# A change to a kernel

A Trainium2 kernel in Tile for eight cores. Each change is traced through the code before it is run; then its result is given, and at the end why.

## The inputs

From the reference program:

~~~python
D_MODEL = 2048
BATCH = 1
SEQ = 256
DEPTH = 2
N_A_LAYERS = DEPTH // 2
N_B_LAYERS = DEPTH - N_A_LAYERS
SSM_EXPAND = 2
D_INNER = SSM_EXPAND * D_MODEL
SSM_HEAD_DIM = 64
SSM_HEADS = D_INNER // SSM_HEAD_DIM
SSM_GROUPS = 8
SSM_HEADS_PER_GROUP = SSM_HEADS // SSM_GROUPS
SSM_STATE = 128
CONV_K = 4
SSD_CHUNK = 256
CONV_DIM = D_INNER + 2 * SSM_GROUPS * SSM_STATE
A_IN_DIM = D_INNER + CONV_DIM + SSM_HEADS
GNORM_GROUPS = SSM_GROUPS
ATT_HEADS = 16
ATT_HEAD_DIM = D_MODEL // ATT_HEADS
ATT_WIDTH = ATT_HEADS * ATT_HEAD_DIM
B_IN_DIM = 2 * ATT_WIDTH
KV_DIM = 2 * ATT_WIDTH
MOBA_BLOCK = 256
MOBA_TOPK = 3
Q_CHUNK = 32
ROPE_THETA = 10000.0
EPS = 1e-5
kernel_name = "yoco_mamba2_moba_hybrid"
_drawn_inputs = setup_float32
def setup_float32(seed: int = 0) -> dict:
    key = jax.random.key(0)
    ks = jax.random.split(key, 20)
    f32 = jnp.float32
    def nrm(k, shape, scale):
        return jax.random.normal(k, shape, f32) * scale
    def gain(k, shape):
        return 1.0 + 0.01 * jax.random.normal(k, shape, f32)
    dt = jnp.exp(jax.random.uniform(ks[5], (N_A_LAYERS, SSM_HEADS), f32)
                 * (math.log(0.1) - math.log(0.001)) + math.log(0.001))
    dt_bias = dt + jnp.log(-jnp.expm1(-dt))
    return {
        "x": jax.random.normal(ks[0], (BATCH, SEQ, D_MODEL), f32),
        "a_norm_g": gain(ks[1], (N_A_LAYERS, D_MODEL)),
        "a_w_in": nrm(ks[2], (N_A_LAYERS, D_MODEL, A_IN_DIM), D_MODEL ** -0.5),
        "a_conv_w": nrm(ks[3], (N_A_LAYERS, CONV_K, CONV_DIM), CONV_K ** -0.5),
        "a_conv_b": nrm(ks[4], (N_A_LAYERS, CONV_DIM), 0.01),
        "a_dt_bias": dt_bias,
        "a_A_log": jnp.log(jax.random.uniform(ks[6], (N_A_LAYERS, SSM_HEADS), f32, 1.0, 16.0)),
        "a_D": 1.0 + 0.1 * jax.random.normal(ks[7], (N_A_LAYERS, SSM_HEADS), f32),
        "a_gnorm_g": gain(ks[8], (N_A_LAYERS, D_INNER)),
        "a_w_out": nrm(ks[9], (N_A_LAYERS, D_INNER, D_MODEL), D_INNER ** -0.5),
        "kv_norm_g": gain(ks[10], (D_MODEL,)),
        "w_kv": nrm(ks[11], (D_MODEL, KV_DIM), D_MODEL ** -0.5),
        "b_norm_g": gain(ks[12], (N_B_LAYERS, D_MODEL)),
        "b_w_in": nrm(ks[13], (N_B_LAYERS, D_MODEL, B_IN_DIM), D_MODEL ** -0.5),
        "b_w_out": nrm(ks[14], (N_B_LAYERS, ATT_WIDTH, D_MODEL), ATT_WIDTH ** -0.5),
        "final_norm_g": gain(ks[15], (D_MODEL,)),
    }
def setup_float32(seed=0):
    import zlib
    import numpy as np
    out = dict(_drawn_inputs(seed))
    spreads = {}
    factors = {'a_norm_g': 5.022,
     'a_conv_b': 5.757,
     'a_gnorm_g': 7.993,
     'kv_norm_g': 8.0,
     'b_norm_g': 8.0,
     'final_norm_g': 166.176,
     'a_D': 12.813}
    for name, (base, spread) in spreads.items():
        noise = np.random.default_rng([zlib.crc32(name.encode()), seed]).standard_normal(out[name].shape)
        drawn = base * np.exp(spread * noise) if base else spread * noise
        out[name] = __import__('jax').numpy.asarray(drawn.astype(out[name].dtype))
    for name, factor in factors.items():
        out[name] = (out[name] * factor).astype(out[name].dtype)
    return out
def setup_inputs():
    return {k: jnp.asarray(v).astype(jnp.bfloat16) for k, v in setup_float32(0).items()}
~~~

## The kernel

This version passes the check below. Parts that the changes do not touch are left out, as marked.

~~~python
from contextlib import ExitStack
import numpy as np
import ml_dtypes
import concourse.bass as bass
from concourse import mybir
BF = mybir.dt.bfloat16
F = mybir.dt.float32
H = mybir.dt.float16
AL = mybir.AluOpType
AF = mybir.ActivationFunctionType
AX = mybir.AxisListType
GROUPS = [list(range(8))]
EPS = 1e-5
def input_shard_spec():
    return {
        "a_w_out": (None, None, ("core_a", "core_b", "hbm")),
        "b_w_out": (None, None, ("core_a", "core_b", "hbm")),
        "final_norm_g": (("core_a", "core_b", "hbm"),),
        "kv_norm_g": (("core_a", "core_b", "hbm"),),
        "b_norm_g": (None, ("core_a", "core_b", "hbm")),
        "a_gnorm_g": (None, ("core_a", "core_b", "hbm")),
        "a_D": (None, ("core_a", "core_b", "hbm")),
        "a_dt_bias": (None, ("core_a", "core_b", "hbm")),
        "a_A_log": (None, ("core_a", "core_b", "hbm")),
    }
def _consts():
    ident = np.eye(128, dtype=np.float32)
# ... lines 28 to 40 left out
def kernel(tc, ins, outs):
# ... lines 42 to 48 left out
    w_in = ins["a_w_in"][0]
    ET = mybir.EngineType
    with tc.sbuf_pool(name="sb", bufs=1) as sb, \
            tc.psum_pool(name="pb", bufs=4) as pb, tc.psum_pool(name="pt", bufs=2) as pt, \
            tc.psum_pool(name="pm", bufs=2) as pm, ExitStack() as es:
        esa = es.enter_context(ExitStack())
        sa = esa.enter_context(tc.sbuf_pool(name="sa", bufs=1))
        wk = esa.enter_context(tc.sbuf_pool(name="wka", bufs=2))
        def S(name, shape, dt=BF, tag=None):
            return sb.tile(shape, dt, name=name, tag=tag or name)
        def SA(name, shape, dt=BF):
            return sa.tile(shape, dt, name=name)
        xs_in = SA("x_tok", [128, 2, 2048])
        cbt = S("cbt", [128, 512])
        mneg = S("mneg", [128, 128])
        cht = S("cht", [128, 768], H)
        idf = S("idf", [128, 128], F)
        rowa = SA("rowa", [16, 128])
        rows = SA("rows", [5, 768])
        rows2 = SA("rows2", [2, 512])
        wx = S("wx", [128, 16, 512], tag="w0")
        wz = [S("wzk%d" % i, [128, 4, 512], tag="wz%d" % i) for i in range(4)]
        wbc = S("wbc", [128, 2, 16, 128], tag="w1")
        wd = SA("wd", [128, 16, 8])
        wo = S("wo", [128, 32, 256])
        wq0 = [S("wq0%d" % i, [128, 8, 256]) for i in range(4)]
        xown = S("xown", [128, 2, 256])
        fg = S("fg", [128, 256])
        par = S("par", [128, 3, 8])
        Y = [S("Y%d" % h, [128, 8, 512], H) for h in range(2)]
        KX = [S("KX%d" % h, [128, 8, 256], H) for h in range(2)]
        QX = [S("QX%d" % h, [128, 8, 256], H) for h in range(2)]
        SS = [S("SS%d" % h, [128, 8, 1], F) for h in range(2)]
        O = [S("O%d" % h, [128, 8, 256], H) for h in range(2)]
        FN = [S("FN%d" % h, [128, 8, 129], F) for h in range(2)]
        cc = es.enter_context(tc.collective(replica_groups=GROUPS, sems=12,
                                            shared_outs=[t[:] for t in Y + KX + QX + SS + O + FN]))
        es.enter_context(tc.manual_schedule(engines={ET.PE, ET.Activation, ET.DVE, ET.SP, ET.Pool}))
        semi = [0]
        def allgather(dst, src):
            s = cc.sems[semi[0]]
            semi[0] += 1
            inc = cc.remote_dma_broadcast_einops(dst, src, remote_sem=s, repeat="R p f -> S p R f")
            cc.wait_inc(s, inc, acquire=[dst])
        XC = ((0, 640), (640, 1280), (1280, 1792), (1792, 2048))
        pidp = nc.gpsimd.partition_id()
        pid = None
        for i, (a, b) in enumerate(XC):
            if i == 2:
                pid = nc.sync.partition_id()
            nc.sync.dma_start(out=xs_in[:, :, a:b], in_=x[:, a:b].rearrange("(h p) c -> p h c", p=128))
        nc.scalar.preload_act_table_set("natural_log_exp_and_others")
        nc.scalar.dma_start(out=rowa[:], in_=ins["a_norm_g"][0].rearrange("(k c) -> k c", c=128))
        nc.sync.dma_start(out=cbt[:], in_=c_bf[:, :])
        nc.sync.dma_start(out=par[:, 0], in_=ins["a_dt_bias"][0:1, :].broadcast_to([128, 8]))
        nc.sync.dma_start(out=par[:, 1], in_=ins["a_A_log"][0:1, :].broadcast_to([128, 8]))
        nc.vector.memset(rows2[:], 0.0)
        dum = S("dum", [128, 512])
        nc.vector.memset(dum[:], 0.0)
        cw = ins["a_conv_w"][0]
        cbias = ins["a_conv_b"]
        nc.gpsimd.dma_start(out=rows[0:4, 512:768].rearrange("t (a c) -> t a c", a=2),
                            in_=cw[:, 4096:6144].rearrange("t (a g c) -> t a g c", a=2, g=8)[:, :, bass.ds(pidp, 1), :].rearrange("t a g c -> t a (g c)"))
        nc.gpsimd.dma_start(out=rows[4:5, 512:768].rearrange("t (a c) -> t a c", a=2),
                            in_=cbias[:, 4096:6144].rearrange("t (a g c) -> t a g c", a=2, g=8)[:, :, bass.ds(pidp, 1), :].rearrange("t a g c -> t a (g c)"))
        nc.gpsimd.dma_start(out=rows[0:4, 0:512], in_=cw[:, bass.ds(pidp * 512, 512)])
        nc.gpsimd.dma_start(out=rows[4:5, 0:512], in_=cbias[:, bass.ds(pidp * 512, 512)])
        def wld(dst, src):
            nc.sync.dma_start(out=dst, in_=src.rearrange("(k p) c -> p k c", p=128))
        wld(wd[:], w_in[:, bass.ds(pid * 8 + 10240, 8)])
        wld(wbc[:, 0], w_in[:, bass.ds(pid * 128 + 8192, 128)])
        wld(wbc[:, 1], w_in[:, bass.ds(pid * 128 + 9216, 128)])
        for k in range(0, 16, 4):
            wld(wx[:, k:k + 4], w_in[k * 128:k * 128 + 512, bass.ds(pid * 512 + 4096, 512)])
        for k in range(0, 16, 4):
            wld(wz[k // 4][:], w_in[k * 128:k * 128 + 512, bass.ds(pid * 512, 512)])
        nc.sync.dma_start(out=cht[:], in_=c_h[:, :])
        nc.sync.dma_start(out=idf[:], in_=c_f[:, :])
        nc.sync.dma_start(out=xown[:], in_=x[:, bass.ds(pid * 256, 256)].rearrange("(h p) c -> p h c", p=128))
        wot = ins["a_w_out"][0]
        for k in range(0, 32, 16):
            wld(wo[:, k:k + 16], wot[k * 128:k * 128 + 2048, :])
        wkv = ins["w_kv"]
        bwi = ins["b_w_in"][0]
        for i in range(2):
            wld(wq0[i][:], bwi[i * 1024:i * 1024 + 1024, bass.ds(pid * 256, 256)])
        ident = cbt[:, 0:128]
        u01 = cbt[:, 128:384]
        low = cbt[:, 384:512]
        identh = cht[:, 0:128]
        mask = cht[:, 128:256]
        cosf = [cht[:, 256:384], cht[:, 384:512]]
        sinf = [cht[:, 512:640], cht[:, 640:768]]
        ones = S("ones", [128, 1])
# ... lines 143 to 147 left out
        def warm(n):
            for _ in range(n):
                pw = pm.tile([128, 512], F, name="pw", tag="m")
                nc.tensor.matmul(pw[:], lhsT=dum[:, 0:128], rhs=dum[:], start=True, stop=True)
        warm(10)
        ga = SA("ga", [128, 16], F)
        pga = pt.tile([128, 512], BF, name="pga", tag="tr")
        nc.tensor.transpose(pga[:, 0:16], rowa[:], ident[0:16, 0:16])
        ssx = S("ssx", [128, 2, 4], F)
        for j, (a, b) in enumerate(XC):
            ja = wk.tile([128, 640], BF, name="ja", tag="ja")
            nc.scalar.activation(ja[:, 0:b - a], xs_in[:, 0, a:b], AF.Square, accum_out=ssx[:, 0, j:j + 1])
            jd = wk.tile([128, 640], BF, name="jd", tag="jd")
# ... lines 161 to 172 left out
        hT = SA("hT", [128, 16, 256], H)
        pdt = pm.tile([128, 512], F, name="pdt", tag="m")
        pbc = pt.tile([128, 2, 256], F, name="pbc", tag="tr")
        def proj_b(b, k):
            nc.tensor.matmul(pbc[:, b], lhsT=wbc[:, b, k], rhs=hT[:, k],
                             start=(k == 0 and b == 0), stop=(k == 15), skip_group_check=True)
        def proj_dtb(kk):
            for k in (2 * kk, 2 * kk + 1):
                for h in range(2):
                    nc.tensor.matmul(pdt[:, h * 8:h * 8 + 8], lhsT=hT[:, k, h * 128:(h + 1) * 128], rhs=wd[:, k],
                                     start=(k == 0 and h == 0), stop=(k == 15), skip_group_check=True)
                proj_b(0, k)
        for kk in range(8):
            ph = pb.tile([128, 2, 256], F, name="ph", tag="big")
# ... lines 187 to 205 left out
        pcv = pt.tile([128, 8, 16], BF, name="pcv", tag="tr")
# ... lines 207 to 250 left out
        def conv_dve(*tiles):
            for j, psrc in tiles:
                nc.scalar.copy(ub[:, j, 4:260], psrc)
                accs[j] = wk.tile([128, 256], H, name="cacc", tag="cacc%d" % j)
                nc.scalar.activation(accs[j][:], psrc, AF.Identity, bias=cvec[:, j, 4:5], scale=cvec[:, j, 3:4])
            for t in (2, 1, 0):
                for j, _ in tiles:
                    nacc = wk.tile([128, 256], H, name="cacc", tag="cacc%d" % j)
                    nc.vector.scalar_tensor_tensor(nacc[:], ub[:, j, 1 + t:257 + t], cvec[:, j, t:t + 1], accs[j][:], op0=AL.mult, op1=AL.add)
                    accs[j] = nacc
        def silu_dve(j):
            nc.scalar.activation(cx[:, j], accs[j][:], AF.Silu)
        def conv_pe(j, d):
            pcn = pt.tile([128, 256], F, name="pcn", tag="tr")
            for t in (3, 2, 1, 0):
                nc.tensor.matmul(pcn[:], lhsT=dcv[:, d, t], rhs=ub[:, j, 1 + t:257 + t], start=(t == 3), stop=(t == 0))
            accs[j] = pcn
        def silu_pe(j):
            nc.scalar.activation(cx[:, j], accs[j][:], AF.Silu, bias=cvec[:, j, 4:5])
        conv_dve((4, pbc[:, 0]))
        nc.scalar.copy(ub[:, 5, 4:260], pbc[:, 1])
        ed = SA("ed", [128, 8, 3, 128], H)
        mt = ed
        def decay(r):
            pd = pm.tile([128, 512], F, name="pd", tag="m")
            nc.tensor.matmul(pd[:, 0:256], lhsT=La[:, 0, r], rhs=u01, start=True, stop=False, skip_group_check=True)
            nc.tensor.matmul(pd[:, 128:256], lhsT=av[:, 1, r:r + 1].broadcast_to([128, 128]), rhs=u01[:, 0:128],
                             start=False, stop=True, skip_group_check=True)
            nc.tensor.matmul(pd[:, 256:384], lhsT=La[:, 1, r], rhs=u01[:, 0:128], start=False, stop=True, skip_group_check=True)
            nc.scalar.activation(ed[:, r].rearrange("p a b -> p (a b)"), pd[:, 0:384], AF.Exp)
        pxs = {}
        def proj_xs(j, k0, k1):
            if k0 == 0:
                pxs[j] = pb.tile([128, 256], F, name="pxs", tag="big")
            for k in range(k0, k1):
                nc.tensor.matmul(pxs[j][:], lhsT=wx[:, k, j * 128:(j + 1) * 128], rhs=hT[:, k],
                                 start=(k == 0), stop=(k == 15))
        cbx = {}
        def mixes(r):
            nc.vector.tensor_tensor(mt[:, r:r + 2], ed[:, r:r + 2], cbx["m"][:].unsqueeze(1).broadcast_to([128, 2, 3, 128]), op=AL.mult)
        py = {}
        pz = {}
        def proj_z(h, j, k0=0, k1=16):
            if j % 2 == 0 and k0 == 0:
                pz[h, j // 2] = pb.tile([128, 2, 128], F, name="pz", tag="big")
            for k in range(k0, k1):
                nc.tensor.matmul(pz[h, j // 2][:, j % 2], lhsT=wz[k // 4][:, k % 4, j * 128:(j + 1) * 128], rhs=hT[:, k, h * 128:(h + 1) * 128],
                                 start=(k == 0 and j % 2 == 0), stop=(k == 15), skip_group_check=True)
        xdt = SA("xdt", [128, 2, 8, 64], H)
        def xdt_pair(q):
            px = pt.tile([128, 2, 2, 128], H, name="px", tag="tr")
            for h in range(2):
                for i in range(2):
                    nc.tensor.transpose(px[:, h, i], cx[:, 2 * q + i, h * 128:(h + 1) * 128], identh)
            for h in range(2):
                nc.vector.tensor_tensor(xdt[:, h, 4 * q:4 * q + 4], px[:, h].rearrange("p j (i d) -> p (j i) d", i=2),
                                        dt[:, h, 4 * q:4 * q + 4].unsqueeze(2).broadcast_to([128, 4, 64]), op=AL.mult)
        def y_pair(h, q):
            blocks = [(0, 0)] if h == 0 else [(0, 1), (1, 2)]
            for i in range(2):
                j = 2 * q + i
                nc.tensor.matmul(py[h, q][:, i], lhsT=dD[:, j], rhs=cx[:, j, h * 128:(h + 1) * 128],
                                 start=(i == 0), stop=False, skip_group_check=True)
                for r in (2 * j, 2 * j + 1):
                    po = (r % 2) * 64
                    for n, (s, b) in enumerate(blocks):
                        nc.tensor.matmul(py[h, q][po:po + 64, i], lhsT=xdt[:, s, r], rhs=mt[:, r, b],
                                         start=False, stop=(n == len(blocks) - 1), skip_group_check=True)
        yg = [SA("yg%d" % h, [128, 4, 128], F) for h in range(2)]
        ygn = [SA("ygn%d" % h, [128, 4, 128], F) for h in range(2)]
        gate_sz = [[None, None], [None, None]]
        def gate_z(h, q):
            zp = pz[h, q][:]
            sz = wk.tile([128, 2, 128], H, name="sz", tag="sz%d" % q)
            nc.scalar.activation(sz[:], zp, AF.Silu)
            gate_sz[h][q] = sz
        def gate_y(h, q):
            nc.vector.tensor_tensor(yg[h][:, 2 * q:2 * q + 2], py[h, q][:], gate_sz[h][q][:], op=AL.mult)
            sq = wk.tile([128, 2, 128], BF, name="sq", tag="sq%d" % q)
            nc.scalar.activation(sq[:], yg[h][:, 2 * q:2 * q + 2], AF.Square)
            return sq
        def gate_norm(h, sqs):
            pss = pm.tile([128, 512], F, name="pss", tag="m")
            for j in range(4):
                nc.tensor.matmul(pss[:, 0:1], lhsT=sqs[j // 2][:, j % 2], rhs=ones[:], start=(j == 0), stop=(j == 3))
            ms = wk.tile([128, 1], F, name="ms", tag="ms")
            nc.vector.tensor_scalar(ms[:], pss[:, 0:1], 1.0 / 512, EPS * 2.0 ** -10, op0=AL.mult, op1=AL.add)
            rg = wk.tile([128, 1], F, name="rg", tag="rg")
            nc.gpsimd.tensor_tensor(rg[:], ms[:], nhalf[:, 0:1], op=AL.pow)
            for j in range(4):
                nc.scalar.activation(ygn[h][:, j], yg[h][:, j], AF.Copy, scale=cvec2[:, j, 0:1])
            return rg
        def gate_out(h, rg):
            prg = pm.tile([128, 512], F, name="prg", tag="m")
            nc.tensor.matmul(prg[:, 0:128], lhsT=rg[:, 0:1].broadcast_to([128, 128]), rhs=idf[:], start=True, stop=True)
            yn = wk.tile([128, 4, 128], H, name="yn", tag="yn")
            nc.vector.tensor_tensor(yn[:], ygn[h][:], prg[:, 0:128].unsqueeze(1).broadcast_to([128, 4, 128]), op=AL.mult)
            allgather(Y[h][:], yn[:].rearrange("p a b -> p (a b)"))
        for j in range(2):
            proj_xs(j, 0, 4)
        decay(0)
# ... lines 352 to 370 left out
        proj_xs(2, 4, 16)
        conv_dve((0, pxs[0][:]), (1, pxs[1][:]))
        nc.scalar.copy(ub[:, 2, 4:260], pxs[2][:])
        pcb = pm.tile([128, 512], F, name="pcb", tag="m")
        nc.tensor.matmul(pcb[:, 0:256], lhsT=cx[:, 4, 0:128], rhs=cx[:, 5], start=True, stop=True, skip_group_check=True)
        nc.tensor.matmul(pcb[:, 256:384], lhsT=cx[:, 4, 128:256], rhs=cx[:, 5, 128:256], start=False, stop=True, skip_group_check=True)
        cbm = SA("cbm", [128, 3, 128], H)
        nc.vector.tensor_tensor(cbm[:, 0], pcb[:, 0:128], mask, op=AL.mult)
        nc.vector.tensor_scalar(cbm[:, 1], pcb[:, 128:256], 2.0 ** -5, None, op0=AL.mult)
        cbx["m"] = cbm
        nc.vector.tensor_tensor(cbm[:, 2], pcb[:, 256:384], mask, op=AL.mult)
        pcv2 = pt.tile([128, 4, 16], BF, name="pcv2", tag="tr")
        for j in range(4):
            nc.tensor.transpose(pcv2[:, j, 0:2], rows2[:, j * 128:(j + 1) * 128], ident[0:2, 0:2])
        cvec2 = S("cvec2", [128, 4, 2], F)
        proj_xs(3, 4, 16)
        conv_pe(2, 2)
        silu_dve(0)
        silu_dve(1)
        silu_pe(2)
        nc.vector.tensor_copy(cvec2[:], pcv2[:, :, 0:2])
        mixes(0)
        mixes(2)
        nc.scalar.copy(ub[:, 3, 4:260], pxs[3][:])
        py[0, 0] = pb.tile([128, 2, 128], F, name="py", tag="big")
        proj_z(0, 0)
        conv_pe(3, 1)
        silu_pe(3)
        xdt_pair(0)
        mixes(4)
        mixes(6)
        proj_z(0, 1)
        y_pair(0, 0)
        py[0, 1] = pb.tile([128, 2, 128], F, name="py", tag="big")
        gate_z(0, 0)
        xdt_pair(1)
        sq0 = gate_y(0, 0)
        proj_z(0, 2)
        y_pair(0, 1)
        proj_z(0, 3)
        gate_z(0, 1)
        sq1 = gate_y(0, 1)
        py[1, 0] = pb.tile([128, 2, 128], F, name="py", tag="big")
        y_pair(1, 0)
        proj_z(1, 0)
        rg = gate_norm(0, (sq0, sq1))
        proj_z(1, 1, 0, 8)
        gate_out(0, rg)
        proj_z(1, 1, 8, 16)
        gate_z(1, 0)
        sq0 = gate_y(1, 0)
        wq1 = [S("wq1%d" % i, [128, 8, 256], tag="wz%d" % i) for i in range(4)]
        wb = S("wb", [128, 16, 256], tag="w0")
        def ld_vz(i):
            w, c0 = ((wkv, 2048), (bwi, 2048))[i // 2]
            k = (i % 2) * 8
            nc.gpsimd.dma_start(out=wq1[i][:], in_=w[k * 128:k * 128 + 1024, bass.ds(pidp * 256 + c0, 256)].rearrange("(k p) c -> p k c", p=128))
        def ld_k(i):
            nc.gpsimd.dma_start(out=wq0[2 + i][:], in_=wkv[i * 1024:i * 1024 + 1024, bass.ds(pidp * 256, 256)].rearrange("(k p) c -> p k c", p=128))
        def ld_wb(k):
            nc.gpsimd.dma_start(out=wb[:, k:k + 8], in_=ins["b_w_out"][0, k * 128:k * 128 + 1024, :].rearrange("(k p) c -> p k c", p=128))
        ld_k(0)
        ld_k(1)
        py[1, 1] = pb.tile([128, 2, 128], F, name="py", tag="big")
        y_pair(1, 1)
        proj_z(1, 2)
        proj_z(1, 3)
        gate_z(1, 1)
        sq1 = gate_y(1, 1)
        rg = gate_norm(1, (sq0, sq1))
        xnT = S("xnT", [128, 2, 2, 128], H)
        W = [{}, {}]
        def w_mm(h, ct, k0, k1):
            if k0 == 0:
                W[h][ct] = pb.tile([128, 128], F, name="pxo", tag="big")
                nc.tensor.matmul(W[h][ct][:], lhsT=xown[:, h, ct * 128:(ct + 1) * 128], rhs=ident,
                                 start=True, stop=False)
            for k in range(k0, k1):
                nc.tensor.matmul(W[h][ct][:], lhsT=wo[:, k, ct * 128:(ct + 1) * 128],
                                 rhs=Y[h][:, k // 4, (k % 4) * 128:(k % 4 + 1) * 128],
                                 start=False, stop=(k == 31))
        def w_out(h, ct, k0=0):
            d = W[h]
            w_mm(h, ct, k0, 32)
            pxo = d[ct]
            if ct == 0:
                d["kv"] = wk.tile([128, 2, 128], H, name="kvx", tag="kvx")
                d["qz"] = wk.tile([128, 2, 128], H, name="qzx", tag="qzx")
                d["sq"] = wk.tile([128, 2, 128], BF, name="sqn", tag="sqn")
            kv, qz, sq = d["kv"], d["qz"], d["sq"]
            gk, gb = cvec2[:, ct, 1:2], cvec2[:, 2 + ct, 1:2]
            nc.vector.tensor_scalar(qz[:, ct], pxo[:], gb, None, op0=AL.mult)
            nc.scalar.activation(kv[:, ct], pxo[:], AF.Copy, scale=gk)
            nc.scalar.activation(sq[:, ct], pxo[:], AF.Square)
            if ct == 1:
                allgather(QX[h][:], qz[:].rearrange("p a b -> p (a b)"))
                allgather(KX[h][:], kv[:].rearrange("p a b -> p (a b)"))
            nc.vector.tensor_copy(xnT[:, h, ct], pxo[:])
        def w_ss(h):
            sq = W[h]["sq"]
            psn = pm.tile([128, 512], F, name="psn", tag="m")
            for ct in range(2):
                nc.tensor.matmul(psn[:, 0:1], lhsT=sq[:, ct], rhs=ones[:], start=(ct == 0), stop=(ct == 1))
            ssp = wk.tile([128, 1], F, name="ssp", tag="ssp")
            nc.vector.tensor_copy(ssp[:], psn[:, 0:1])
            allgather(SS[h][:], ssp[:])
        w_mm(0, 0, 0, 8)
        gate_out(1, rg)
        ld_vz(0)
        nc.scalar.preload_act_table_set("exp_and_others")
        esa.close()
        wk = es.enter_context(tc.sbuf_pool(name="wkb", bufs=2, reuse_waits="tile"))
        w_out(0, 0, 8)
        w_out(0, 1)
        w_out(1, 0)
        w_ss(0)
        ld_vz(1)
        ld_vz(2)
        ld_vz(3)
        w_out(1, 1)
        KT = S("KT", [128, 2, 2, 128], H)
        V = S("V", [128, 2, 256], H)
        SC = 128 ** -0.5
        A = [{}, {}]
        def rn_chain(h):
            d = A[h]
            ssum = wk.tile([128, 1], F, name="ssum", tag="ssum")
            nc.vector.tensor_reduce(ssum[:], SS[h][:].rearrange("p a b -> p (a b)"), axis=AX.X, op=AL.add)
            msn = wk.tile([128, 1], F, name="msn", tag="msn")
            nc.vector.tensor_scalar(msn[:], ssum[:], 1.0 / 2048, EPS, op0=AL.mult, op1=AL.add)
            d["rn"] = rn = wk.tile([128, 1], F, name="rn", tag="rn")
            nc.gpsimd.tensor_tensor(rn[:], msn[:], nhalf[:, 0:1], op=AL.pow)
            d["rnh"] = rnh = wk.tile([128, 1], F, name="rnh", tag="rnh")
            nc.vector.tensor_scalar(rnh[:], rn[:], 0.5, None, op0=AL.mult)
            d["pqk"] = pb.tile([128, 2, 256], F, name="pqk", tag="big")
            d["pv"] = pb.tile([128, 256], F, name="pv", tag="big")
            d["pz"] = pb.tile([128, 256], F, name="pz2", tag="big")
        def rn_bcast(h):
            d = A[h]
            prn = pm.tile([128, 512], F, name="prn", tag="m")
            nc.tensor.matmul(prn[:, 0:128], lhsT=d["rn"][:, 0:1].broadcast_to([128, 128]), rhs=idf[:], start=True, stop=True)
            d["rnb"] = rnb = wk.tile([128, 128], F, name="rnb", tag="rnb")
            nc.scalar.copy(rnb[:], prn[:, 0:128])
        def lx(t, k):
            return t[:, k // 2, (k % 2) * 128:(k % 2 + 1) * 128]
        def proj_qk(h, i):
            src = QX[h] if i == 0 else KX[h]
            for k in range(16):
                nc.tensor.matmul(A[h]["pqk"][:, i], lhsT=lx(src, k), rhs=wq0[2 * i + k // 8][:, k % 8],
                                 start=(k == 0 and i == 0), stop=(k == 15), skip_group_check=True)
        def proj_v(h):
            for k in range(16):
                nc.tensor.matmul(A[h]["pv"][:], lhsT=lx(KX[h], k), rhs=wq1[k // 8][:, k % 8],
                                 start=(k == 0), stop=(k == 15), skip_group_check=True)
            nc.scalar.activation(V[:, h], A[h]["pv"][:], AF.Copy, scale=A[h]["rnh"][:, 0:1])
        def proj_zt(h, ct):
            for k in range(16):
                nc.tensor.matmul(A[h]["pz"][:, ct * 128:(ct + 1) * 128], lhsT=wq1[2 + k // 8][:, k % 8, ct * 128:(ct + 1) * 128],
                                 rhs=lx(QX[h], k), start=(k == 0 and ct == 0), stop=(k == 15), skip_group_check=True)
        def rope(h):
            d = A[h]
            qk = wk.tile([128, 4, 2, 64], H, name="qk", tag="qk")
            nc.scalar.activation(qk[:].rearrange("p a b c -> p (a b c)"), d["pqk"][:].rearrange("p a b -> p (a b)"),
                                 AF.Copy, scale=d["rn"][:, 0:1])
            ra = wk.tile([128, 4, 2, 64], H, name="ra", tag="ra")
            rb = wk.tile([128, 4, 2, 64], H, name="rb", tag="rb")
            cs = cosf[h].rearrange("p (b c) -> p b c", b=2).unsqueeze(1).broadcast_to([128, 4, 2, 64])
            nc.vector.tensor_tensor(ra[:], qk[:], cs, op=AL.mult)
            for b in range(2):
                sn = sinf[h][:, b * 64:(b + 1) * 64].unsqueeze(1).broadcast_to([128, 4, 64])
                nc.vector.tensor_tensor(rb[:, :, b], qk[:, :, 1 - b], sn, op=AL.mult)
            rq = wk.tile([128, 4, 128], H, name="rq", tag="rq")
# ... lines 543 to 545 left out
        def qk_t(h):
            d = A[h]
            ptq = pt.tile([128, 4, 128], H, name="ptq", tag="tr")
            for i in range(4):
                nc.tensor.transpose(ptq[:, i], d["rq"][:, i], identh)
            d["qT"] = qT = wk.tile([128, 2, 128], H, name="qT", tag="qT")
            nc.vector.tensor_copy(qT[:], ptq[:, 0:2])
            nc.scalar.copy(KT[:, :, h], ptq[:, 2:4])
        def zgate(h):
            d = A[h]
            d["zr"] = zr = wk.tile([128, 2, 128], H, name="zr2", tag="zr2")
            nc.vector.tensor_tensor(zr[:], d["pz"][:].rearrange("p (a b) -> p a b", a=2),
                                    d["rnb"][:].unsqueeze(1).broadcast_to([128, 2, 128]), op=AL.mult)
            d["th"] = th = wk.tile([128, 2, 128], H, name="zt2", tag="zt2")
            nc.scalar.activation(th[:], zr[:], AF.Tanh, scale=0.5)
        def zgate2(h):
            d = A[h]
            d["sz"] = sz = wk.tile([128, 2, 128], H, name="sz2", tag="sz2")
            nc.vector.scalar_tensor_tensor(sz[:], d["th"][:], 1.0, d["zr"][:], op0=AL.add, op1=AL.mult)
        def scores(h):
            d = A[h]
            n = (h + 1) * 128
            psc = [pm.tile([128, 256], F, name="psc", tag="m") for _ in range(2)]
# ... lines 569 to 572 left out
            mx = wk.tile([128, 2], F, name="mx", tag="mx")
            nmx = wk.tile([128, 2], F, name="nmx", tag="nmx")
            sm = wk.tile([128, 2], F, name="sm", tag="sm")
            rs = wk.tile([128, 2], F, name="rs", tag="rs")
            pe = wk.tile([128, 2, 256], H, name="pe", tag="pe")
            d["pn"] = pn = wk.tile([128, 2, 256], H, name="pn", tag="pn")
# ... lines 579 to 586 left out
        def pv_t(h):
            d = A[h]
            n = (h + 1) * 128
            d["pT"] = pT = wk.tile([128, 2, 256], H, name="pT", tag="pT")
            for hd in range(2):
                ptp = pt.tile([128, 256], H, name="ptp", tag="tr")
                for b in range(h + 1):
                    nc.tensor.transpose(ptp[:, b * 128:(b + 1) * 128], d["pn"][:, hd, b * 128:(b + 1) * 128], identh)
                if hd == 0:
                    nc.vector.tensor_copy(pT[:, hd, 0:n], ptp[:, 0:n])
                else:
                    nc.scalar.copy(pT[:, hd, 0:n], ptp[:, 0:n])
        def pv_o(h):
            d = A[h]
            pT = d["pT"]
            d["poo"] = poo = pm.tile([128, 2, 128], F, name="poo", tag="m")
            for hd in range(2):
                for b in range(h + 1):
                    nc.tensor.matmul(poo[:, hd], lhsT=V[:, b, hd * 128:(hd + 1) * 128], rhs=pT[:, hd, b * 128:(b + 1) * 128],
                                     start=(hd == 0 and b == 0), stop=(b == h), skip_group_check=True)
            oT = wk.tile([128, 2, 128], H, name="oT", tag="oT")
            nc.vector.tensor_tensor(oT[:], poo[:], d["sz"][:], op=AL.mult)
            allgather(O[h][:], oT[:].rearrange("p a b -> p (a b)"))
        def b_out(h, k0, k1):
            if k0 == 0:
                pf = A[h]["pf"] = pb.tile([128, 256], F, name="pf", tag="big")
                for ct in range(2):
                    nc.tensor.matmul(pf[:, ct * 128:(ct + 1) * 128], lhsT=xnT[:, h, ct], rhs=identh,
                                     start=(ct == 0), stop=False, skip_group_check=True)
            pf = A[h]["pf"]
            for k in range(k0, k1):
                nc.tensor.matmul(pf[:], lhsT=lx(O[h], k), rhs=wb[:, k],
                                 start=False, stop=(k == 15), skip_group_check=True)
        def b_send(h):
            pf = A[h]["pf"]
            sqf = wk.tile([128, 256], BF, name="sqf", tag="sqf")
            pay = wk.tile([128, 129], F, name="pay", tag="pay")
            nc.scalar.activation(sqf[:], pf[:], AF.Square, accum_out=pay[:, 128:129])
            nc.vector.scalar_tensor_tensor(pay[:, 0:128].bitcast(H), pf[:], 2.0 ** -7, fg[:], op0=AL.mult, op1=AL.mult)
            allgather(FN[h][:], pay[:])
        def final(h):
            fs = wk.tile([128, 1], F, name="fs", tag="fs")
            nc.vector.tensor_reduce(fs[:], FN[h][:, :, 128:129].rearrange("p a b -> p (a b)"), axis=AX.X, op=AL.add)
            fm = wk.tile([128, 1], F, name="fm", tag="fm")
            nc.vector.tensor_scalar(fm[:], fs[:], 1.0 / 2048, EPS, op0=AL.mult, op1=AL.add)
            rf = wk.tile([128, 1], F, name="rf", tag="rf")
            nc.gpsimd.tensor_tensor(rf[:], fm[:], nhalf[:, 0:1], op=AL.pow)
            fo = wk.tile([128, 8, 256], BF, name="fo", tag="fo")
            for i in range(2):
                nc.vector.tensor_scalar(fo[:, 4 * i:4 * i + 4], FN[h][:, 4 * i:4 * i + 4, 0:128].bitcast(H), rf[:, 0:1], 2.0 ** 7,
                                        op0=AL.mult, op1=AL.mult)
                nc.sync.dma_start(out=out[0, h * 128:(h + 1) * 128, i * 1024:(i + 1) * 1024],
                                  in_=fo[:, 4 * i:4 * i + 4].rearrange("p a b -> p (a b)"))
        rn_chain(0)
        proj_qk(0, 0)
        w_ss(1)
        for k in (0, 8):
            ld_wb(k)
        nc.gpsimd.dma_start(out=fg[:], in_=ins["final_norm_g"].rearrange("(a c) -> a c", a=1).broadcast_to([128, 256]))
        proj_qk(0, 1)
        rn_bcast(0)
        rope(0)
# ... lines 649 to 654 left out
        zgate(0)
        proj_qk(1, 0)
        pv_t(0)
        zgate2(0)
        proj_qk(1, 1)
        rope(1)
        pv_o(0)
# ... lines 662 to 680 left out
~~~

## The check

Each version is built for the chip and then run in the instruction-level simulator with its race detector on. The run must end, and the outputs must be finite and agree with the reference within bounds. A version can fail by a data race, a semaphore race, a deadlock, NaN or inf, wrong values, a read of memory that it has not written, or a refusal by the build. The simulator fills memory that was never written with NaN and refuses most reads of bytes that still belong to an earlier tile. Tile gives a tile its slot at its first write; tiles of one tag take their slots in the order in which the code first writes them, while other ready work may be reordered; a deadlock over slots is found when the kernel is built.

## Change 1, to the kernel above

~~~diff
--- before.py
+++ after.py
@@ -66,23 +66,24 @@
         rowa = SA("rowa", [16, 128])
         rows = SA("rows", [5, 768])
         rows2 = SA("rows2", [2, 512])
-        wx = S("wx", [128, 16, 512], tag="w0")
+        wx = [S("wx%d" % i, [128, 4, 512], tag="w%d" % i) for i in range(4)]
         wz = [S("wzk%d" % i, [128, 4, 512], tag="wz%d" % i) for i in range(4)]
-        wbc = S("wbc", [128, 2, 16, 128], tag="w1")
+        wbc = S("wbc", [128, 2, 16, 128], tag="wbc")
         wd = SA("wd", [128, 16, 8])
         wo = S("wo", [128, 32, 256])
         wq0 = [S("wq0%d" % i, [128, 8, 256]) for i in range(4)]
         xown = S("xown", [128, 2, 256])
         fg = S("fg", [128, 256])
         par = S("par", [128, 3, 8])
-        Y = [S("Y%d" % h, [128, 8, 512], H) for h in range(2)]
+        Y = [S("Y%d" % i, [128, 8, 256], H) for i in range(4)]
+        RG = [S("RG%d" % h, [128, 8, 1], F) for h in range(2)]
         KX = [S("KX%d" % h, [128, 8, 256], H) for h in range(2)]
         QX = [S("QX%d" % h, [128, 8, 256], H) for h in range(2)]
         SS = [S("SS%d" % h, [128, 8, 1], F) for h in range(2)]
         O = [S("O%d" % h, [128, 8, 256], H) for h in range(2)]
         FN = [S("FN%d" % h, [128, 8, 129], F) for h in range(2)]
-        cc = es.enter_context(tc.collective(replica_groups=GROUPS, sems=12,
-                                            shared_outs=[t[:] for t in Y + KX + QX + SS + O + FN]))
+        cc = es.enter_context(tc.collective(replica_groups=GROUPS, sems=16,
+                                            shared_outs=[t[:] for t in Y + RG + KX + QX + SS + O + FN]))
         es.enter_context(tc.manual_schedule(engines={ET.PE, ET.Activation, ET.DVE, ET.SP, ET.Pool}))
         semi = [0]
         def allgather(dst, src):
@@ -119,7 +120,7 @@
         wld(wbc[:, 0], w_in[:, bass.ds(pid * 128 + 8192, 128)])
         wld(wbc[:, 1], w_in[:, bass.ds(pid * 128 + 9216, 128)])
         for k in range(0, 16, 4):
-            wld(wx[:, k:k + 4], w_in[k * 128:k * 128 + 512, bass.ds(pid * 512 + 4096, 512)])
+            wld(wx[k // 4][:], w_in[k * 128:k * 128 + 512, bass.ds(pid * 512 + 4096, 512)])
         for k in range(0, 16, 4):
             wld(wz[k // 4][:], w_in[k * 128:k * 128 + 512, bass.ds(pid * 512, 512)])
         nc.sync.dma_start(out=cht[:], in_=c_h[:, :])
@@ -283,7 +284,7 @@
             if k0 == 0:
                 pxs[j] = pb.tile([128, 256], F, name="pxs", tag="big")
             for k in range(k0, k1):
-                nc.tensor.matmul(pxs[j][:], lhsT=wx[:, k, j * 128:(j + 1) * 128], rhs=hT[:, k],
+                nc.tensor.matmul(pxs[j][:], lhsT=wx[k // 4][:, k % 4, j * 128:(j + 1) * 128], rhs=hT[:, k],
                                  start=(k == 0), stop=(k == 15))
         cbx = {}
         def mixes(r):
@@ -317,7 +318,6 @@
                         nc.tensor.matmul(py[h, q][po:po + 64, i], lhsT=xdt[:, s, r], rhs=mt[:, r, b],
                                          start=False, stop=(n == len(blocks) - 1), skip_group_check=True)
         yg = [SA("yg%d" % h, [128, 4, 128], F) for h in range(2)]
-        ygn = [SA("ygn%d" % h, [128, 4, 128], F) for h in range(2)]
         gate_sz = [[None, None], [None, None]]
         def gate_z(h, q):
             zp = pz[h, q][:]
@@ -325,6 +325,11 @@
             nc.scalar.activation(sz[:], zp, AF.Silu)
             gate_sz[h][q] = sz
         def gate_y(h, q):
+            yn = wk.tile([128, 2, 128], H, name="yn", tag="yn")
+            for i in range(2):
+                nc.vector.scalar_tensor_tensor(yn[:, i], py[h, q][:, i], cvec2[:, 2 * q + i, 0:1], gate_sz[h][q][:, i],
+                                               op0=AL.mult, op1=AL.mult)
+            allgather(Y[2 * h + q][:], yn[:].rearrange("p a b -> p (a b)"))
             nc.vector.tensor_tensor(yg[h][:, 2 * q:2 * q + 2], py[h, q][:], gate_sz[h][q][:], op=AL.mult)
             sq = wk.tile([128, 2, 128], BF, name="sq", tag="sq%d" % q)
             nc.scalar.activation(sq[:], yg[h][:, 2 * q:2 * q + 2], AF.Square)
@@ -337,15 +342,7 @@
             nc.vector.tensor_scalar(ms[:], pss[:, 0:1], 1.0 / 512, EPS * 2.0 ** -10, op0=AL.mult, op1=AL.add)
             rg = wk.tile([128, 1], F, name="rg", tag="rg")
             nc.gpsimd.tensor_tensor(rg[:], ms[:], nhalf[:, 0:1], op=AL.pow)
-            for j in range(4):
-                nc.scalar.activation(ygn[h][:, j], yg[h][:, j], AF.Copy, scale=cvec2[:, j, 0:1])
-            return rg
-        def gate_out(h, rg):
-            prg = pm.tile([128, 512], F, name="prg", tag="m")
-            nc.tensor.matmul(prg[:, 0:128], lhsT=rg[:, 0:1].broadcast_to([128, 128]), rhs=idf[:], start=True, stop=True)
-            yn = wk.tile([128, 4, 128], H, name="yn", tag="yn")
-            nc.vector.tensor_tensor(yn[:], ygn[h][:], prg[:, 0:128].unsqueeze(1).broadcast_to([128, 4, 128]), op=AL.mult)
-            allgather(Y[h][:], yn[:].rearrange("p a b -> p (a b)"))
+            allgather(RG[h][:], rg[:])
         for j in range(2):
             proj_xs(j, 0, 4)
         decay(0)
@@ -393,6 +390,15 @@
         mixes(2)
         nc.scalar.copy(ub[:, 3, 4:260], pxs[3][:])
         py[0, 0] = pb.tile([128, 2, 128], F, name="py", tag="big")
+        wq1 = [S("wq1%d" % i, [128, 8, 256], tag="w%d" % i) for i in range(4)]
+        def ld_vz(i):
+            w, c0 = ((wkv, 2048), (bwi, 2048))[i // 2]
+            k = (i % 2) * 8
+            nc.gpsimd.dma_start(out=wq1[i][:], in_=w[k * 128:k * 128 + 1024, bass.ds(pidp * 256 + c0, 256)].rearrange("(k p) c -> p k c", p=128))
+        def ld_k(i):
+            nc.gpsimd.dma_start(out=wq0[2 + i][:], in_=wkv[i * 1024:i * 1024 + 1024, bass.ds(pidp * 256, 256)].rearrange("(k p) c -> p k c", p=128))
+        def ld_wb(i):
+            nc.gpsimd.dma_start(out=wb[i][:], in_=ins["b_w_out"][0, i * 1024:i * 1024 + 1024, :].rearrange("(k p) c -> p k c", p=128))
         proj_z(0, 0)
         conv_pe(3, 1)
         silu_pe(3)
@@ -405,89 +411,65 @@
         gate_z(0, 0)
         xdt_pair(1)
         sq0 = gate_y(0, 0)
+        ld_k(0)
         proj_z(0, 2)
         y_pair(0, 1)
         proj_z(0, 3)
         gate_z(0, 1)
         sq1 = gate_y(0, 1)
+        ld_k(1)
         py[1, 0] = pb.tile([128, 2, 128], F, name="py", tag="big")
         y_pair(1, 0)
         proj_z(1, 0)
-        rg = gate_norm(0, (sq0, sq1))
-        proj_z(1, 1, 0, 8)
-        gate_out(0, rg)
-        proj_z(1, 1, 8, 16)
+        proj_z(1, 1)
+        gate_norm(0, (sq0, sq1))
         gate_z(1, 0)
         sq0 = gate_y(1, 0)
-        wq1 = [S("wq1%d" % i, [128, 8, 256], tag="wz%d" % i) for i in range(4)]
-        wb = S("wb", [128, 16, 256], tag="w0")
-        def ld_vz(i):
-            w, c0 = ((wkv, 2048), (bwi, 2048))[i // 2]
-            k = (i % 2) * 8
-            nc.gpsimd.dma_start(out=wq1[i][:], in_=w[k * 128:k * 128 + 1024, bass.ds(pidp * 256 + c0, 256)].rearrange("(k p) c -> p k c", p=128))
-        def ld_k(i):
-            nc.gpsimd.dma_start(out=wq0[2 + i][:], in_=wkv[i * 1024:i * 1024 + 1024, bass.ds(pidp * 256, 256)].rearrange("(k p) c -> p k c", p=128))
-        def ld_wb(k):
-            nc.gpsimd.dma_start(out=wb[:, k:k + 8], in_=ins["b_w_out"][0, k * 128:k * 128 + 1024, :].rearrange("(k p) c -> p k c", p=128))
-        ld_k(0)
-        ld_k(1)
+        ld_vz(0)
         py[1, 1] = pb.tile([128, 2, 128], F, name="py", tag="big")
         y_pair(1, 1)
         proj_z(1, 2)
         proj_z(1, 3)
         gate_z(1, 1)
         sq1 = gate_y(1, 1)
-        rg = gate_norm(1, (sq0, sq1))
-        xnT = S("xnT", [128, 2, 2, 128], H)
-        W = [{}, {}]
-        def w_mm(h, ct, k0, k1):
-            if k0 == 0:
-                W[h][ct] = pb.tile([128, 128], F, name="pxo", tag="big")
-                nc.tensor.matmul(W[h][ct][:], lhsT=xown[:, h, ct * 128:(ct + 1) * 128], rhs=ident,
-                                 start=True, stop=False)
-            for k in range(k0, k1):
-                nc.tensor.matmul(W[h][ct][:], lhsT=wo[:, k, ct * 128:(ct + 1) * 128],
-                                 rhs=Y[h][:, k // 4, (k % 4) * 128:(k % 4 + 1) * 128],
-                                 start=False, stop=(k == 31))
-        def w_out(h, ct, k0=0):
-            d = W[h]
-            w_mm(h, ct, k0, 32)
-            pxo = d[ct]
-            if ct == 0:
-                d["kv"] = wk.tile([128, 2, 128], H, name="kvx", tag="kvx")
-                d["qz"] = wk.tile([128, 2, 128], H, name="qzx", tag="qzx")
-                d["sq"] = wk.tile([128, 2, 128], BF, name="sqn", tag="sqn")
-            kv, qz, sq = d["kv"], d["qz"], d["sq"]
-            gk, gb = cvec2[:, ct, 1:2], cvec2[:, 2 + ct, 1:2]
-            nc.vector.tensor_scalar(qz[:, ct], pxo[:], gb, None, op0=AL.mult)
-            nc.scalar.activation(kv[:, ct], pxo[:], AF.Copy, scale=gk)
-            nc.scalar.activation(sq[:, ct], pxo[:], AF.Square)
-            if ct == 1:
-                allgather(QX[h][:], qz[:].rearrange("p a b -> p (a b)"))
-                allgather(KX[h][:], kv[:].rearrange("p a b -> p (a b)"))
-            nc.vector.tensor_copy(xnT[:, h, ct], pxo[:])
-        def w_ss(h):
-            sq = W[h]["sq"]
-            psn = pm.tile([128, 512], F, name="psn", tag="m")
+        wb = [S("wb%d" % i, [128, 8, 256], tag="wz%d" % i) for i in range(2)]
+        xn = S("xn", [128, 2, 256], H)
+        acc = [S("acc%d" % i, [128, 256], F) for i in range(2)]
+        def w_group(h, r):
+            pw = pb.tile([128, 256], F, name="pwo", tag="big")
+            for j in range(4):
+                nc.tensor.matmul(pw[:], lhsT=Y[2 * h + j // 2][:, r, (j % 2) * 128:(j % 2 + 1) * 128], rhs=wo[:, 4 * r + j],
+                                 start=(j == 0), stop=(j == 3))
+            src = xown[:, h] if r == 0 else acc[(r - 1) % 2][:]
+            dst = xn[:, h] if r == 7 else acc[r % 2][:]
+            nc.vector.scalar_tensor_tensor(dst, pw[:], RG[h][:, r], src, op0=AL.mult, op1=AL.add)
+        def x_send(h):
+            sq = wk.tile([128, 256], BF, name="sqn", tag="sqn")
+            ssp = wk.tile([128, 1], F, name="ssp", tag="ssp")
+            nc.scalar.activation(sq[:], xn[:, h], AF.Square, accum_out=ssp[:])
+            pxt = pt.tile([128, 2, 128], H, name="pxt", tag="tr")
             for ct in range(2):
-                nc.tensor.matmul(psn[:, 0:1], lhsT=sq[:, ct], rhs=ones[:], start=(ct == 0), stop=(ct == 1))
-            ssp = wk.tile([128, 1], F, name="ssp", tag="ssp")
-            nc.vector.tensor_copy(ssp[:], psn[:, 0:1])
+                nc.tensor.transpose(pxt[:, ct], xn[:, h, ct * 128:(ct + 1) * 128], identh)
+            for dst, c in ((QX, 2), (KX, 0)):
+                g = wk.tile([128, 2, 128], H, name="gx", tag="gx%d" % c)
+                nc.vector.tensor_tensor(g[:], pxt[:], cvec2[:, c:c + 2, 1:2].broadcast_to([128, 2, 128]), op=AL.mult)
+                allgather(dst[h][:], g[:].rearrange("p a b -> p (a b)"))
             allgather(SS[h][:], ssp[:])
-        w_mm(0, 0, 0, 8)
-        gate_out(1, rg)
-        ld_vz(0)
+        for r in range(3):
+            w_group(0, r)
+        gate_norm(1, (sq0, sq1))
         nc.scalar.preload_act_table_set("exp_and_others")
         esa.close()
         wk = es.enter_context(tc.sbuf_pool(name="wkb", bufs=2, reuse_waits="tile"))
-        w_out(0, 0, 8)
-        w_out(0, 1)
-        w_out(1, 0)
-        w_ss(0)
         ld_vz(1)
+        for r in range(3, 8):
+            w_group(0, r)
+        w_group(1, 0)
+        x_send(0)
         ld_vz(2)
         ld_vz(3)
-        w_out(1, 1)
+        for r in range(1, 8):
+            w_group(1, r)
         KT = S("KT", [128, 2, 2, 128], H)
         V = S("V", [128, 2, 256], H)
         SC = 128 ** -0.5
@@ -513,9 +495,9 @@
             nc.scalar.copy(rnb[:], prn[:, 0:128])
         def lx(t, k):
             return t[:, k // 2, (k % 2) * 128:(k % 2 + 1) * 128]
-        def proj_qk(h, i):
+        def proj_qk(h, i, k0=0, k1=16):
             src = QX[h] if i == 0 else KX[h]
-            for k in range(16):
+            for k in range(k0, k1):
                 nc.tensor.matmul(A[h]["pqk"][:, i], lhsT=lx(src, k), rhs=wq0[2 * i + k // 8][:, k % 8],
                                  start=(k == 0 and i == 0), stop=(k == 15), skip_group_check=True)
         def proj_v(h):
@@ -610,13 +592,11 @@
         def b_out(h, k0, k1):
             if k0 == 0:
                 pf = A[h]["pf"] = pb.tile([128, 256], F, name="pf", tag="big")
-                for ct in range(2):
-                    nc.tensor.matmul(pf[:, ct * 128:(ct + 1) * 128], lhsT=xnT[:, h, ct], rhs=identh,
-                                     start=(ct == 0), stop=False, skip_group_check=True)
+                nc.tensor.matmul(pf[:], lhsT=identh, rhs=xn[:, h], start=True, stop=False)
             pf = A[h]["pf"]
             for k in range(k0, k1):
-                nc.tensor.matmul(pf[:], lhsT=lx(O[h], k), rhs=wb[:, k],
-                                 start=False, stop=(k == 15), skip_group_check=True)
+                nc.tensor.matmul(pf[:], lhsT=lx(O[h], k), rhs=wb[k // 8][:, k % 8],
+                                 start=False, stop=(k == 15))
         def b_send(h):
             pf = A[h]["pf"]
             sqf = wk.tile([128, 256], BF, name="sqf", tag="sqf")
@@ -638,10 +618,11 @@
                 nc.sync.dma_start(out=out[0, h * 128:(h + 1) * 128, i * 1024:(i + 1) * 1024],
                                   in_=fo[:, 4 * i:4 * i + 4].rearrange("p a b -> p (a b)"))
         rn_chain(0)
-        proj_qk(0, 0)
-        w_ss(1)
-        for k in (0, 8):
-            ld_wb(k)
+        proj_qk(0, 0, 0, 8)
+        x_send(1)
+        proj_qk(0, 0, 8, 16)
+        for i in range(2):
+            ld_wb(i)
         nc.gpsimd.dma_start(out=fg[:], in_=ins["final_norm_g"].rearrange("(a c) -> a c", a=1).broadcast_to([128, 256]))
         proj_qk(0, 1)
         rn_bcast(0)
~~~

### Trace

1. Hunks in order.
(a) `wx` becomes four tiles under `w0`..`w3`; `wbc` gets its own tag; `Y` becomes four [128, 8, 256] fp16 tiles; `RG` is two [128, 8, 1] fp32 tiles; `sems=16`.
(b) The load writes `wx[k // 4][:]` and `proj_xs` indexes `wx[k // 4][:, k % 4]`.
(c) `ygn` and `gate_out` go. `gate_y` writes a fp16 `yn` and gathers it; `gate_norm` gathers `rg`.
(d) `wq1` moves to `w0`..`w3`, `wb` to `wz0`/`wz1`; `ld_k` and `ld_vz` move earlier.
(e) `w_group`, `x_send`, `xn` and `acc` replace `w_mm`, `w_out`, `w_ss` and `xnT`.
(f) `proj_qk` takes a k range; `b_out` seeds through `identh`; `x_send(1)` sits inside the split `proj_qk(0, 0)`.

2. Semaphores. Gathers number 4 (Y) + 2 (RG) + 2 (QX) + 2 (KX) + 2 (SS) + 2 (O) + 2 (FN) = 16, and `semi[0] += 1` gives each its own of `sems=16`. Every destination is in `shared_outs`. No two gathers share a count.

3. Slots by tag. Each `wx[i]` is 4*512*2 = 4096 bytes and each `wq1[i]` 8*256*2 = 4096. The last read of `wx` is `proj_xs(3, 4, 16)`, traced before `ld_vz(0)`. `wb[0]` and `wb[1]` replace `wz[0]` and `wz[1]`, last read in `proj_z(1, 3)`, long before `ld_wb`. `ld_k` fills `wq0[2]` and `wq0[3]`, which nothing else wrote. The name `wb` is bound before `ld_wb` is called. Space changes by about 2 KiB for `acc` while 4 KiB of `ygn` goes, so no sum is needed.

4. Indices of `w_group`. For r=0, j=0..3: `Y[2h + j//2][:, 0, (j%2)*128...]` against `wo[:, j]`. For r=3: `wo[:, 12..15]`, channels 1536..2047, core 3's 512. For r=7: `wo[:, 28..31]`. `gate_y(h, q)` sends channel blocks 2q and 2q+1 into `Y[2h+q]`, so they match. The output is [128 tokens, 256], and `RG[h][:, r]` is [128, 1] per token, core r's group norm. Factoring the per-token scale out of the sum over one group is algebraically exact.

5. The chain of `acc`. r=0 adds `xown` into `acc[0]`; r=1 reads `acc[0]` and writes `acc[1]`; r=7 reads `acc[0]` and writes `xn`. `w_group(1, 0)` overwrites `acc[0]` after that read on the same engine, with dependences tracked by Tile. Each instruction has one PSUM tensor, `pw`, which satisfies the one-PSUM-input rule.

6. `x_send`. The transpose of fp16 `xn` goes to a fp16 `pxt`, two blocks of 128, even and contiguous. QX takes `cvec2[:, 2:4, 1:2]` and KX takes `cvec2[:, 0:2, 1:2]`, matching the old `gb` and `gk`. `accum_out=ssp[:]` sums this core's 256 columns per token. `b_out` with `identh` gives `xn[:, h]` in token-by-column form, one `start` over the whole bank. These close.

7. Deadlock? `pwo` rotates through the four slots of `big`; its release needs RG[0], which comes from `gate_norm(0)`, traced earlier on every core. `gate_norm(1)` follows three groups on VectorE, and those wait only for half 0. `yn` has two slots; the third write waits for the first send, which needs nothing later. `rg` uses two slots for two calls. While `pqk` is open, the transposes of `x_send(1)` go to another tile and hence another bank. No cycle shows.

8. Is `yn` still in range? Before, `yn` was `ygn` (fp32) times the broadcast `rg`, so fp16 received a normalised value times a gain near 8. Now `nc.vector.scalar_tensor_tensor(yn[:, i], py[h, q][:, i], cvec2[:, 2 * q + i, 0:1], gate_sz[h][q][:, i], ...)` stores y * silu(z) * gain unnormalised. The only scale is 2^-5: `EPS * 2.0 ** -10` and `2.0 ** -5` on `cbm[:, 1]`. fp16 ends at 65504.

9. Magnitudes from the inputs. `a_norm_g` is near 5.022 and `a_w_in` has scale D_MODEL^-0.5, so the projections have deviation near 5. `a_conv_w` has 4 taps of scale 0.5, so the convolved values also have deviation near 5. silu of these averages near 2, so B·C over 128 states is about 128*2*2, some 450 to 500. dt is softplus of a value of deviation 5 plus a bias between about -6.9 and -2.2; it exceeds 8 for somewhat under 1% of (token, head) pairs.

10. Can the product overflow? The value stored is about dt * 500 * x * silu(z) * 8 / 32 = 125 * dt * x * silu(z), so overflow needs dt * x * silu(z) above about 520. With dt = 8 that is x * silu(z) above 65, such as 8 by 8, each 1.6 deviations; two independent values give that in about 1 to 2% of cases. Multiplied by under 1% for dt, about 1e-4 of 256 * 4096, some 1e6 elements: on the order of a hundred.

11. Does anything lower this? Decay acts on earlier tokens only, not on the token's own term, and a state written by a large dt persists through later tokens of small dt, which adds more large elements. `cvec2` is copied as it stands from the transposed rows, and the old code needed the unscaled gain there, since `rg` alone cancels the 2^-5. The left-out lines cannot shrink x, B, C, dt or z without altering the reference's nonlinear functions. `py` and `yg` are fp32 and `sq` is bf16, so the old path had no such limit.

12. Consequence. A fp16 element past 65504 becomes inf in `yn`. The gather carries it to all cores; `w_group` multiplies it by `wo`, so `pw` holds inf or NaN over that token's 256 columns, and `RG` is finite and cannot rescue it. `rg` itself stays finite because `sq` is bf16 with fp32 accumulation. The Trainium skill does not say how VectorE rounds an overflowing fp16 write; saturation would instead give finite clipped values in few elements.

13. Weighing. Slots, semaphores, indices and operand rules close. The one fault is the range of the unnormalised fp16 `yn`; it rests on the drawn data, not on the schedule, and the estimate of about a hundred overflows leaves margin for errors of several times. The forecast is inf on the way, then NaN in the outputs.

Verdict before the run: it produces NaN or inf (chance of passing: 17 in 100).

### Result

The version produced NaN or inf.

~~~text
concourse.bass_interp.WorkerFailure: Worker process crashed during simulation: 5 (exit code 1)
Worker 5 raised bass_rust.NonfiniteError: yn_672 has 19 nonfinite elements, 0.0579833984375%
~~~

## Trying a fix

Steps 8 to 12 found it: on worker 5, 19 of the 128 * 256 = 32768 elements of `yn_672`, 0.058 percent, are nonfinite. A repair must shrink `yn` by an exact power of two; `RG`, fp32, can return it without another fp16 rounding.

~~~diff
--- before.py
+++ after.py
@@ -340,5 +340,5 @@
                 nc.tensor.matmul(pss[:, 0:1], lhsT=sqs[j // 2][:, j % 2], rhs=ones[:], start=(j == 0), stop=(j == 3))
             ms = wk.tile([128, 1], F, name="ms", tag="ms")
-            nc.vector.tensor_scalar(ms[:], pss[:, 0:1], 1.0 / 512, EPS * 2.0 ** -10, op0=AL.mult, op1=AL.add)
+            nc.vector.tensor_scalar(ms[:], pss[:, 0:1], 2.0 ** -16 / 512, EPS * 2.0 ** -26, op0=AL.mult, op1=AL.add)
             rg = wk.tile([128, 1], F, name="rg", tag="rg")
             nc.gpsimd.tensor_tensor(rg[:], ms[:], nhalf[:, 0:1], op=AL.pow)
@@ -386,5 +386,6 @@
         silu_dve(1)
         silu_pe(2)
-        nc.vector.tensor_copy(cvec2[:], pcv2[:, :, 0:2])
+        nc.vector.tensor_scalar(cvec2[:, :, 0:1], pcv2[:, :, 0:1], 2.0 ** -8, None, op0=AL.mult)
+        nc.vector.tensor_copy(cvec2[:, :, 1:2], pcv2[:, :, 1:2])
         mixes(0)
         mixes(2)
~~~

Column 0 of `cvec2` carries 2^-8, so `yn` overflows only where the old value passed about 16.8 million. Both terms of `ms` carry 2^-16, so `rg` grows by exactly 2^8 and `w_group` cancels it. Column 1 is unchanged. Typical `yn` stays near 0.05 or more, so fp16 keeps its bits. No tile or semaphore is added. The risk left is a fault in the later lines that the stop in `yn` hid. Chance of passing: 85 in 100.

The patched version passed the check.

The pass confirms that the range of `yn` was the fault and that no fault it hid fails the check; the version was not run on a chip. It cures the range on these inputs, at the price of one more VectorE instruction and a scaled gain column. "A repair must shrink `yn`" is too strong: a bf16 or fp32 store also has the range. "Typical `yn` stays near 0.05" guesses at left-out lines.

## Why change 1 failed

A value stored in fp16 has to stay within 65504, whatever later factor would bring it down; the limit comes from the dtype `H` of the tile. Before the change, `gate_out` multiplied the fp32 `ygn` by the broadcast `rg` before the one rounding to fp16.

On a chip the run would be harmed too if the write gives inf, since the code gathers `yn` and multiplies it into every column of that token. No finite fp16 value is right for those elements, though how the chip rounds such a write was not tested.

The trace in hindsight. The forecast was right, by the true cause. Step 8 decided it, by comparing the old normalised `yn` with the new one; steps 9 and 10 sized it.

Step 10 is loose: "about 1 to 2% of cases" for a product above 65 with both factors positive should be about 0.8%. In units of 5 × 5 the threshold is 2.6; about 1.5% of products pass it, but half have both factors negative, where silu is small. The estimated total stays near a hundred or somewhat below.

Steps 8 to 11 rest partly on left-out lines: the mask's scale, `dt` and the skip term. Step 11 is too strong in saying that those lines cannot shrink `dt`: a factor applied after the softplus would leave that function as it is. The result settles step 12's doubt for the simulator only: the write is nonfinite, not clipped. NaN in the outputs was not seen, since the simulator stopped at `yn`. The patched version's pass bears out step 13's view that nothing else was wrong, as far as the check sees.

To carry over. When a change moves a normalising factor past a store in fp16, bound the unnormalised value at that store from the inputs' scales, tails included, and compare it with 65504.
